# A change to a kernel

A Trainium2 kernel in Tile. Each change is traced through the code before it is run; then its result is given, and at the end why.

## The inputs

From the reference program:

~~~python
D_MODEL = 1024
BATCH = 1
SEQ = 512
DEPTH = 2
HEAD_DIM = 64
EPS = 1e-6
LRU_WIDTH = D_MODEL // 2
LRU_BLOCKS = 8
LRU_BLOCK = LRU_WIDTH // LRU_BLOCKS
LRU_CONV = 4
LRU_C = 8.0
SB_HEADS = 8
SB_WIDTH = SB_HEADS * HEAD_DIM
Q_BLOCK = 128
N_EVEN_SPLITS = 5
SWA_HEADS = D_MODEL // HEAD_DIM
SWA_KV_HEADS = 4
SWA_GROUP = SWA_HEADS // SWA_KV_HEADS
WINDOW = 128
D_FF = 2816
FFN_CONV = 3
N_EVEN = (DEPTH + 1) // 2
N_ODD = DEPTH // 2
N_A_LAYERS = DEPTH // 2
N_B_LAYERS = DEPTH - N_A_LAYERS
DIFF_HEADS = D_MODEL // (2 * HEAD_DIM)
DIL_GROUPS = ((128, 1), (512, 4), (2048, 16))
N_GROUPS = len(DIL_GROUPS)
DIL_HEADS = D_MODEL // HEAD_DIM
D_FF_2 = 4 * D_MODEL
ROPE_THETA = 10000.0
BLOCK = 128
LAM_STD = 0.1
_drawn_inputs = setup_inputs
def setup_inputs(seed=0):
    out = dict(first_inputs(seed))
    for name, value in second_inputs(seed + 1).items():
        if name != "x":
            out[name + "_2"] = value
    return out
def setup_inputs(seed=0):
    import zlib
    import numpy as np
    out = dict(_drawn_inputs(seed))
    spreads = {}
    factors = {'norm_mix_g': 6.274,
     'norm_ffn_g': 5.214,
     'ev_ba': 8.0,
     'ev_bx': 8.0,
     'ev_qn_g': 8.0,
     'ev_kn_g': 8.0,
     'od_qn_g': 8.0,
     'od_kn_g': 8.0,
     'od_sinks': 4.042,
     'ffn_conv_b': 6.882,
     'a_norm_2': 2.862,
     'a_q_gain_2': 5.462,
     'a_k_gain_2': 5.428,
     'a_lam_q1_2': 5.415,
     'a_lam_k1_2': 4.597,
     'a_sub_gain_2': 4.603,
     'kv_norm_2': 8.0,
     'kv_k_gain_2': 8.0,
     'b_norm_2': 8.0,
     'b_q_gain_2': 8.0,
     'm_norm_2': 2.729,
     'a_lam_q2_2': 3.791,
     'a_lam_k2_2': 2.979}
    for name, (base, spread) in spreads.items():
        noise = np.random.default_rng([zlib.crc32(name.encode()), seed]).standard_normal(out[name].shape)
        drawn = base * np.exp(spread * noise) if base else spread * noise
        out[name] = __import__('jax').numpy.asarray(drawn.astype(out[name].dtype))
    for name, factor in factors.items():
        out[name] = (out[name] * factor).astype(out[name].dtype)
    return out
~~~

## The kernel

This version passes the check below. Parts that the changes do not touch are left out, as marked.

~~~python
import heapq
import math
import numpy as np
import concourse.bass as bass
import concourse.tile as tile
from concourse import mybir
from concourse._compat import with_exitstack
F32 = mybir.dt.float32
F32R = mybir.dt.float32r
AF = mybir.ActivationFunctionType
ALU = mybir.AluOpType
AX = mybir.AxisListType
P = 128
S = 512
D = 1024
KC = 8
EPS = 1e-6
NEG = -1e30
FFN_C = 22
SC = 0.125
LAM_INIT = 0.8 - 0.6 * math.exp(-0.3 * 0)
VEC = {}
# ... lines 23 to 32 left out
NVEC = _n
ROW = {}
# ... lines 35 to 41 left out
NROW = _n
LAT = 0.15
SETS = {
# ... lines 45 to 50 left out
SET_OF = {f: k for k, (_, fs) in SETS.items() for f in fs}
class Op:
    __slots__ = ("eng", "cost", "fn", "tab", "lat", "task", "prio", "twin")
    def __init__(s, eng, cost, fn, tab=None, lat=LAT, prio=None):
        s.eng, s.cost, s.fn, s.tab, s.lat, s.prio = eng, cost, fn, tab, lat, prio
        s.twin = None
class Event:
    def __init__(s, flow):
        s.flow, s.done, s.wait = flow, False, []
    def set(s):
        if not s.done:
            s.done = True
            for t in s.wait:
                s.flow.at(s.flow.now, s.flow.step, t, None)
class Task:
    def __init__(s, gen, prio, done):
        s.gen, s.prio, s.done, s.left = gen, prio, done, 0
class Flow:
    def __init__(s, load_table):
        s.now, s.heap, s.n = 0.0, [], 0
        s.busy = dict.fromkeys("TVAGD", False)
        s.pend = {e: [] for e in "TVAGD"}
        s.free, s.waiting = {}, {}
        s.table, s.load_table = None, load_table
        s.alive = 0
    def at(s, t, fn, *a):
        s.n += 1
        heapq.heappush(s.heap, (t, s.n, fn, a))
    def event(s):
        return Event(s)
    def pool(s, name, n):
        s.free[name], s.waiting[name] = n, []
    def put(s, name, n=1):
        s.free[name] += n
        still = []
        for t, k, spare in s.waiting[name]:
            if s.free[name] >= k + spare:
                s.free[name] -= k
                s.at(s.now, s.step, t, None)
            else:
                still.append((t, k, spare))
        s.waiting[name] = still
    def spawn(s, gen, prio):
        t = Task(gen, prio, Event(s))
        s.alive += 1
        s.at(s.now, s.step, t, None)
        return t.done
    def step(s, t, _):
        while True:
# ... lines 100 to 122 left out
            for op in r + twins:
                op.task = t
                s.n += 1
                p = (P_ATT_T if op.eng == "T" and t.prio in (P_FIN, P_ATT) else t.prio) if op.prio is None else op.prio
                if op.eng == "T" and t.prio in (P_FIN, P_ATT):
                    s.at(s.now + LAG, s.push, (p, s.n, op))
                else:
# ... lines 130 to 134 left out
    def push(s, w):
        s.pend["T"].append(w)
        s.dispatch("T")
    def dispatch(s, e):
        q = s.pend[e]
        if not q or s.busy[e]:
            return
        if e == "A":
# ... lines 143 to 148 left out
        cost = op.cost
        if op.tab is not None and op.tab != s.table:
            s.table = op.tab
            s.load_table(SETS[op.tab][0])
# ... lines 153 to 157 left out
    def idle(s, e):
        s.busy[e] = False
        s.dispatch(e)
    def finish(s, op):
        t = op.task
        t.left -= 1
        if t.left == 0:
            s.step(t, None)
    def run(s):
        while s.heap:
            s.now, _, fn, a = heapq.heappop(s.heap)
            fn(*a)
        assert s.alive == 0, (s.alive, s.free, {k: len(v) for k, v in s.waiting.items()})
MORE = 2
LAG = 0.5
NA, NT, NWK, NW, NSP = 33, 14, 4, 6, 6
P_ADA, P_FETCH, NAD = 9, 9, 4
N0 = 3
CC = 7
P_LRU = 5
P_TAB = 1
NPJ, NPS, NPT, NPO = 3, 2, 2, 1
P_SOON, P_SECOND, P_LO2, P_LO, P_CRIT, P_ATT_T, P_MAIN, P_W, P_FIN, P_ATT, P_BG = 0.5, 0.7, 0.6, -1, 0, 1, 2, 3, 2.9, 5, 9
@with_exitstack
def body(ctx, tc, I, out, upto=8):
    nc = tc.nc
    T, V, A, G = nc.tensor, nc.vector, nc.scalar, nc.gpsimd
    ctx.enter_context(tc.manual_schedule())
    cp = ctx.enter_context(tc.tile_pool(name="cp", bufs=1))
    pools = {}
    for name, n in (("a", NA), ("t", NT), ("rp", 8), ("s", 24)):
        pools[name] = ctx.enter_context(tc.tile_pool(name=name, bufs=n))
    psp = ctx.enter_context(tc.tile_pool(name="ps", bufs=8, space=bass.MemoryType.PSUM))
# ... lines 191 to 195 left out
    BUFS = {"qr": 12, "ss": 4, "m0": 4, "p0": 4, "m1": 2, "p1": 2}
    def mk(pool, shape, dt=F32, tag=None):
        cnt[0] += 1
        return pools[pool].tile(list(shape), dt, tag=tag or pool, name=f"{pool}{cnt[0]}", bufs=BUFS.get(tag))
    def big(dt=F32, shape=(P, 2, S)):
        return mk("a", shape, dt)
    def tmp(n=S):
        return mk("t", (P, n))
    def small(n):
        return mk("s", (P, n))
    def bank():
        cnt[0] += 1
        return psp.tile([P, S], F32, tag="b", name=f"b{cnt[0]}")
    def const(name, shape, dt=F32):
        return cp.tile(list(shape), dt, tag=name, name=name)
    def size(ap):
        n = 1
        for d in ap.shape[1:]:
            n *= d
        return n
    def ve(n, fast=False):
        return (0.52 if fast else 1.04) * n * 1e-3 + 0.07
    def ptr(*s):
        return 0.06 * sum(not isinstance(v, float) for v in s)
    def tt(o, a, b, op, prio=None):
        return Op("V", ve(size(o)), lambda: V.tensor_tensor(o, a, b, op), prio=prio)
    def tts(o, a, b, op):
        return Op("V", 1.9e-3 * size(o) + 0.05, lambda: V.tensor_tensor(o, a, b, op))
    def stt(o, a, sc, b, op0, op1, prio=None):
        return Op("V", ve(size(o)) + ptr(sc), lambda: V.scalar_tensor_tensor(o, a, sc, b, op0, op1), prio=prio)
    def ts(o, a, s1, s2, op0, op1=None, fast=True):
        if op1 is None:
            return Op("V", ve(size(o), fast) + ptr(s1), lambda: V.tensor_scalar(o, a, s1, None, op0))
        return Op("V", ve(size(o), fast) + ptr(s1, s2), lambda: V.tensor_scalar(o, a, s1, s2, op0, op1))
    def vcopy(o, a, fast=True):
        return Op("V", ve(size(o), fast), lambda: V.tensor_copy(o, a))
    def red(o, a):
        return Op("V", ve(size(a)), lambda: V.tensor_reduce(o, a, AX.X, ALU.add))
    def recip(o, a):
        return Op("V", 6.4e-3 * size(o) + 0.07, lambda: V.reciprocal(o, a))
    def maxmask(o, a, mask, mx):
        return Op("V", ve(size(o)), lambda: V.tensor_tensor_reduce(
            out=o, in0=a, in1=mask, scale=1.0, scalar=-3e38, op0=ALU.add, op1=ALU.max, accum_out=mx))
    def act(o, a, f, bias=None, scale=1.0, accum=None, prio=None):
        kw = {}
        if bias is not None:
            kw["bias"] = bias
        if accum is not None:
            kw["accum_out"] = accum
        c = 0.83e-3 * size(o) + 0.07 + 0.09 * (not isinstance(scale, float)) + 0.09 * (accum is not None) + 0.12 * (bias is not None)
        return Op("A", c, lambda: A.activation(o, a, f, scale=scale, **kw), tab=SET_OF.get(f.name), prio=prio)
    def acopy(o, a, prio=None):
        return Op("A", 0.83e-3 * size(o) + 0.07, lambda: A.copy(o, a), prio=prio)
    def either(a, b):
        a.twin, b.twin = b, a
        return a
    def copy(o, a):
        return either(acopy(o, a), vcopy(o, a, fast=False))
    def dma(o, a, mb):
        return Op("D", mb * 2.9, lambda: nc.sync.dma_start(o, a), lat=2.2)
    def mm(cost, *args, lat=0.0):
        def go():
            for o, l, r, st, sp in args:
                T.matmul(o, l, r, start=st, stop=sp)
        return Op("T", cost, go, lat=lat)
    def tr(pairs, lat=LAT):
        def go():
            for o, a in pairs:
                T.transpose(o, a, ident)
        return Op("T", 0.109 * len(pairs), go, lat=lat)
    def fr(n):
        return n / 2400 + 0.0133
    fr_ = fr
    def f4(n):
        return max(0.222, n / 600 + 0.0133)
    def f4h(n):
        return max(0.21, n / 1200 + 0.03)
# ... lines 273 to 292 left out
    def vv(name, j=None):
        o, w = VEC[name]
        return vec[:, o : o + w] if j is None else vec[:, o + j : o + j + 1]
    def rr(name, a=0, n=None):
        o, w = ROW[name]
        n = w - a if n is None else n
        return row[:, o + a : o + a + n]
    def mod(l, s):
        return mods[l][:, s * 8 : s * 8 + 8]
    def bc(ap, n):
        return ap.unsqueeze(2).to_broadcast([P, ap.shape[1], n])
    def rep(ap, n):
        return ap.unsqueeze(1).to_broadcast([P, n, ap.shape[1]])
    class Meeting:
        def __init__(s, n):
            s.n, s.e = n, ev()
        def meet(s):
            s.n -= 1
            if s.n == 0:
                s.e.set()
            yield s.e
    class Latch:
        def __init__(s, n, then):
            s.n, s.then = n, then
        def hit(s):
            s.n -= 1
            if s.n == 0:
                s.then()
    class Unit:
        def __init__(s, key, src, shape, gain):
            s.key, s.src, s.shape, s.gain, s.at = key, src, shape, gain, len(plan)
            s.ready, s.left, s.hi, s.lo = ev(), 2, [None, None], [None, None]
        def w(s, k, cols):
            kc, m = s.shape
            h, k = divmod(k, kc // 2)
            o = k * m
            return s.hi[h][:, o + cols.start : o + cols.stop], s.lo[h][:, o + cols.start : o + cols.stop]
        def free(s):
            put("a", 4)
            put("w", 2)
    plan = []
    def plan_w(key, src, kc=8, gain=None):
        plan.append(Unit(key, src.rearrange("p k m -> p (k m)"), (kc, 2048 // kc), gain))
    def weights():
        for i, u in enumerate(plan):
            for h in range(2):
                yield ("w", 1)
                yield ("a", 3, 0 if i - taken[0] < 2 else NSP)
                spawn(load(u, h), P_W)
# ... lines 342 to 358 left out
    def take(key):
        u = plan[taken[0]]
        taken[0] += 1
        assert u.key == key, (u.key, key)
        yield u.ready
        return u
    class Fm:
        def __init__(s):
            s.n, s.hi, s.lo, s.ready = 0, [], [], []
        def grow(s):
            s.n += 1
            s.hi.append(big(F32R))
            s.lo.append(big(F32R))
            s.ready += [[ev(), ev()] for _ in range(2)]
        def h(s, k):
            return s.hi[k // 2][:, k % 2, :]
        def l(s, k):
            return s.lo[k // 2][:, k % 2, :]
        def free(s):
            put("a", 2 * s.n)
    def fm(n):
        yield ("a", n)
        x = Fm()
        for _ in range(n // 2):
            x.grow()
        return x
    HALF = (slice(0, 256), slice(256, 512))
    def mm3(ps, whi, wlo, hh, hl, first, last):
        n = size(hh)
        return mm(3 * fr(n), (ps, whi, hh, first, False), (ps, whi, hl, False, False), (ps, wlo, hh, False, last))
    kind_of = {}
    ANY = ("pj", "ps", "po")
    def getps(*kinds):
        kinds = kinds or ("pj",)
        kind = next((n for n in kinds if fl.free[n] > 0), kinds[0])
        yield (kind, 1)
        b = bank()
        kind_of[id(b)] = (kind, b)
        return b
    def putps(b):
        put(kind_of.pop(id(b))[0])
    def wt(u, k, j):
        return u.w(k, slice(j * P, (j + 1) * P))
    def proj_fm(u, j, x, ks, k0=0, sl=slice(0, S), kinds=()):
        ps = yield from getps(*kinds)
        for n, k in enumerate(ks):
            for hf in range(2):
                if sl.start < HALF[hf].stop and sl.stop > HALF[hf].start:
                    yield x.ready[k0 + k][hf]
            yield mm3(ps[:, sl], *wt(u, k, j), x.h(k0 + k)[:, sl], x.l(k0 + k)[:, sl], n == 0, n == len(ks) - 1)
        return ps
# ... lines 410 to 425 left out
    def zeros(ps, r):
        return mm(fr(S), (ps, zr, r, True, False))
    def units_k(x, u, release=False):
        yield from u.begin()
        w = yield from take(u.key)
        pss = []
        for tp in range(2):
            pss.append((yield from getps(*ANY)))
        for k in range(8):
            for tp in range(2):
                yield x.ready[k][tp]
                if k == 0:
                    yield zeros(pss[tp], x.h(0))
                for t in range(2):
                    o = pss[tp][:, t * 256 : (t + 1) * 256]
                    tok = slice((2 * tp + t) * P, (2 * tp + t + 1) * P)
                    hh, hl = x.h(k)[:, tok], x.l(k)[:, tok]
                    wh, wl = w.w(k, slice(0, 256))
                    yield mm(3 * fr(256), (o, hh, wh, False, False), (o, hh, wl, False, False), (o, hl, wh, False, k == 7 and t == 1))
            if release and k % 2:
                put("a", 2)
        w.free()
        for tp in range(2):
            spawn(u.fin(pss[tp], tp), P_FIN)
        return u.dst
    def proj_tm(u, x, tpair, kinds=()):
        ps = yield from getps(*kinds)
        for t in range(2):
            o = ps[:, t * 256 : (t + 1) * 256]
            tok = slice((2 * tpair + t) * P, (2 * tpair + t + 1) * P)
            for k in range(8):
                yield x.ready[k][tpair]
                hh, hl = x.h(k)[:, tok], x.l(k)[:, tok]
                wh, wl = u.w(k, slice(0, 256))
                yield mm(3 * fr(256), (o, hh, wh, k == 0, False), (o, hh, wl, False, False), (o, hl, wh, False, k == 7))
        return ps
    def rsqrt(y, s, w1, w2, scale=1.0):
        yield [act(w1, s, AF.Ln, bias=eps[:], scale=scale), ts(w2, s, -0.5 * scale, -0.5 * EPS, ALU.mult, ALU.add)]
        yield act(y, w1, AF.Exp, scale=-0.5)
        yield tt(w1, y, w2, ALU.mult)
        yield tt(w1, w1, y, ALU.mult)
        yield stt(y, w1, 1.5, y, ALU.add, ALU.mult)
    def xnorm(hf, xready, r, rdone):
        sl = HALF[hf]
        yield ("t", 2)
        acc, q = tmp(256), tmp(S)
        for k in range(KC):
            yield xready[k][hf]
            if k == 0:
                yield act(acc, xs[k][:, sl], AF.Square)
            else:
                qq = q[:, (k % 2) * 256 : (k % 2) * 256 + 256]
                yield act(qq, xs[k][:, sl], AF.Square)
                yield tt(acc, acc, qq, ALU.add)
        yield ("pt", 1)
        ps = bank()
        yield mm(f4(256), (ps[:, :256], ones, acc, True, True), lat=LAT)
        yield from rsqrt(r[:, sl], ps[:, :256], q[:, :256], q[:, 256:])
        put("pt")
        put("t", 2)
        rdone.set()
    def xnorm_all(xready, rdone):
        yield ("t", 3)
        acc, q = tmp(), [tmp(), tmp()]
        dst = lambda k: q[k % 2] if k else acc
        for k in range(KC):
            yield xready[k][0]
            ops = [act(dst(k), xs[k], AF.Square)]
            if k > 1:
                ops.append(tt(acc, acc, dst(k - 1), ALU.add))
            yield ops
        yield tt(acc, acc, dst(KC - 1), ALU.add)
        yield ("pt", 1)
        ps = bank()
        yield mm(f4(S), (ps, ones, acc, True, True), lat=LAT)
        yield from rsqrt(rstd, ps, q[0], q[1])
        put("pt")
        put("t", 3)
        rdone.set()
    def h_chunk(x, k, hf, r, g, sh=None):
        sl = HALF[hf]
        yield ("t", 1)
        t = tmp(256)
        hi, lo = x.h(k)[:, sl], x.l(k)[:, sl]
        yield stt(t, xs[k][:, sl], g[:, k : k + 1], r[:, sl], ALU.mult, ALU.mult)
        if sh is None:
            yield acopy(hi, t)
            yield tt(lo, t, hi.bitcast(F32), ALU.subtract, prio=P_LO2 if hf else P_LO)
        else:
            yield act(hi, t, AF.Identity, bias=sh[:, k : k + 1])
            yield stt(lo, t, sh[:, k : k + 1], hi.bitcast(F32), ALU.add, ALU.subtract, prio=P_LO2 if hf else P_LO)
        put("t")
        x.ready[k][hf].set()
    rstd = const("rstd", (P, S))
    def norm_h(x, hf, xready, g, sh=None, pre=None):
        done = ev()
        spawn(xnorm(hf, xready, rstd, done), P_SECOND if hf else P_CRIT)
        yield done
        if pre is not None:
            yield pre
        for k in range(KC):
            spawn(h_chunk(x, k, hf, rstd, g, sh), P_SECOND if hf else P_CRIT)
    class Input:
        def __init__(s, g, sh=None, pre=None, special=None):
            s.begun, s.special, s.args = ev(), special, (g, sh, pre)
            after_[0] = s
        def begin(s):
            s.xready = xr_[0]
            spawn(s.go(), P_CRIT)
        def go(s):
            s.x = yield from fm(KC)
            s.begun.set()
            if s.special is not None:
                yield from s.special(s.x, s.xready)
                return
            for hf in range(2):
                spawn(norm_h(s.x, hf, s.xready, *s.args), P_CRIT)
        def get(s):
            yield s.begun
            return s.x
    after_ = [None]
    def residual(ps, m, sl, g, done, perm=False):
        if perm:
            xv = xs[m].rearrange("p (b j r) -> p b r j", b=4, r=4)[:, sl.start // P : sl.stop // P]
            yield tt(xv, xv, ps[:, sl].rearrange("p (b r j) -> p b r j", r=4, j=32), ALU.add)
        elif g is None:
            yield tt(xs[m][:, sl], ps[:, sl], xs[m][:, sl], ALU.add)
        else:
            yield stt(xs[m][:, sl], ps[:, sl], g[:, m : m + 1], xs[m][:, sl], ALU.mult, ALU.add)
        putps(ps)
        done.set()
    def add_proj(u, x, k0, g, j0=0, nj=None, perm=False):
        kc, m = u.shape
        for j in range(m // P):
            ps = yield from proj_fm(u, j, x, range(kc), k0)
            spawn(residual(ps, j0 + j, slice(0, S), g, ev(), perm), P_FIN)
        u.free()
    def add_half(u, hf, x, k0, g, ready=None, j0=0, perm=False, kinds=()):
        kc, m = u.shape
        for j in range(m // P):
            ps = yield from proj_fm(u, j, x, range(kc), k0, HALF[hf], kinds)
            spawn(residual(ps, j0 + j, HALF[hf], g, ev() if ready is None else ready[j0 + j][hf], perm), P_CRIT)
    def add_both(us, hf, g, ready, perm=False):
        sl = slice(0, S) if hf is None else HALF[hf]
        hs = range(2) if hf is None else (hf,)
        for m0 in range(0, KC, 2):
            pss = []
            for i, (u, x, k0) in enumerate(us):
                kc = u.shape[0]
                for j in range(2):
                    if i == 0:
                        last = us[-1][1]
                        pss.append((yield from getps(*(ANY if last.n and all(last.ready[-1][h].done for h in hs) else ()))))
                    for k in range(kc):
                        for h in hs:
                            yield x.ready[k0 + k][h]
                        yield mm3(pss[j][:, sl], *wt(u, k, m0 + j), x.h(k0 + k)[:, sl], x.l(k0 + k)[:, sl],
                                  i == 0 and k == 0, i == len(us) - 1 and k == kc - 1)
            for j in range(2):
                done = ev() if ready is None else ready[m0 + j][hf]
                spawn(residual(pss[j], m0 + j, sl, g, done, perm), P_FIN if hf is None else P_CRIT)
    def add_last(us, g):
        r = xr_[0] = new_ready()
        after_[0].begin()
        for hf in range(2):
            yield from add_both(us, hf, g, r)
        for u, _, _ in us:
            u.free()
    def add_last2(wide, pair, g):
        r = xr_[0] = new_ready()
        after_[0].begin()
        for hf in range(2):
            sl = HALF[hf]
            for i, (u, x, k0, j0) in enumerate(pair):
                if hf == 0:
                    u = yield from take(u)
                    pair[i] = (u, x, k0, j0)
                nj = u.shape[1] // P
                step = nj if hf == i == 0 and wide else 2
                for ja in range(0, nj, step):
                    pss = []
                    ops = [(v, k, j0, xk + k, y) for v, y, xk in wide for k in range(v.shape[0])]
                    ops += [(u, k, 0, k0 + k, x) for k in range(u.shape[0])]
                    for n, (v, k, jj, kk, y) in enumerate(ops):
                        for j in range(step):
                            if n == 0:
                                pss.append((yield from getps(*ANY)))
                            yield y.ready[kk][hf]
                            yield mm3(pss[j][:, sl], *wt(v, k, jj + ja + j), y.h(kk)[:, sl], y.l(kk)[:, sl], n == 0, n == len(ops) - 1)
                            if n == len(ops) - 1:
                                spawn(residual(pss[j], j0 + ja + j, sl, g, r[j0 + ja + j][hf]), P_CRIT)
        for u in [v[0] for v in wide] + [v[0] for v in pair]:
            u.free()
    def new_ready():
        return [[ev(), ev()] for _ in range(KC)]
    moddone = {(l, s): ev() for l in range(2) for s in range(6)}
    ada_jobs = [(0, [2]), (0, [3, 4]), (0, [5]), (1, [0, 1]), (1, [2, 3]), (1, [4, 5])]
    def ada_half(l, s, hf, done):
        raws, got = [None] * 4, [ev() for _ in range(4)]
        def fetch():
            if l == 0:
                yield ("ad", 4)
                yield ("a", 4)
            for kq in range(4):
                if l == 1:
                    yield ("ad", 1)
                    yield ("a", 1)
                raws[kq] = big()
                yield Op("D", 1.45, lambda: nc.sync.dma_start(raws[kq], I["ada"][s - 2 if l == 0 else 4 + s, hf, kq]), lat=0.0)
                got[kq].set()
        spawn(fetch(), P_FETCH)
        if l == 0:
            for k in range(0, KC, 2):
                yield got[k // 2]
            yield from ada_rows(raws, s * 8 + hf * 4)
            put("a", 4)
            put("ad", 4)
            done.hit()
            return
        yield got[0]
        yield ("t", 1)
        acc = tmp()
        for k in range(KC):
            yield got[k // 2]
            raw = raws[k // 2][:, k % 2, :]
            if k == 0:
                yield ts(acc, raw, silu_c[:, 0:1], None, ALU.mult)
            else:
                yield stt(acc, raw, silu_c[:, k : k + 1], acc, ALU.mult, ALU.add, prio=P_ADA)
            if k % 2 == 1:
                put("a")
                put("ad")
        spawn(ada_fold(acc, s * 32 + hf * 16, done), P_FIN)
    def ada_rows(raws, o):
        yield ("pt", 1)
        ps = bank()
        yield mm(2.0, *[(ps[k % 4 * 32 : k % 4 * 32 + 32, :], silu32[:, k, :], raws[k // 2][:, k % 2, :], k < 4, k > 3) for k in range(KC)], lat=LAT)
        yield ("t", 1)
        rows = tmp()
        yield acopy(rows, ps)
        yield mm(4 * 0.222, *[(ps[:, i : i + 1], rows[:, i * P : i * P + P], one1, True, True) for i in range(4)], lat=LAT)
        put("t")
        b = VEC["ada_b0"][0] + o
        yield tt(mods[0][:, o : o + 4], ps[:, :4], vec[:, b : b + 4], ALU.add)
        put("pt")
    def ada_fold(acc, o, done):
        yield ("t", 1)
        w = tmp()
        yield Op("V", 0.6, lambda: V.transpose(w, acc))
        yield red(adap[:, o : o + 16], w.rearrange("p (b q) -> p b q", q=32))
        put("t", 2)
        done.hit()
    def ada_finish(l, segs):
        s0, n = segs[0], 8 * len(segs)
        if l == 0:
            if 4 in segs:
                yield stt(acol[0, 4], mod(0, 4), 1.0, vv("gf0"), ALU.add, ALU.mult)
            for s in segs:
                moddone[0, s].set()
            return
        late = ev()
        fl.at(fl.now + 15.0, late.set)
        yield late
        yield ("pt", 1)
        ps = bank()
        yield mm(1.0, *[(ps[:, :n], sel4[:, i, :], adap[:, s0 * 32 + i : s0 * 32 + 4 * n : 4], i == 0, i == 3) for i in range(4)], lat=LAT)
        o = VEC[f"ada_b{l}"][0] + s0 * 8
        yield tt(mods[l][:, s0 * 8 : s0 * 8 + n], ps[:, :n], vec[:, o : o + n], ALU.add)
        put("pt")
        for s in segs:
            if s in (1, 4):
                yield stt(acol[l, s], mod(l, s), 1.0, vv("gm1" if s == 1 else "gf1"), ALU.add, ALU.mult)
        for s in segs:
            moddone[l, s].set()
    def ada_bg():
        yield const_done
        halves = []
        for l, segs in ada_jobs:
            done = Latch(2 * len(segs), lambda l=l, segs=segs: spawn(ada_finish(l, segs), P_CRIT))
            halves += [(l, s, hf, done) for s in segs for hf in range(2)]
        def share():
            for l, s, hf, done in halves:
                yield from ada_half(l, s, hf, done)
        spawn(share(), P_FIN)
    class Tok:
        def __init__(s, t):
            s.t, s.ready = t, [ev(), ev()]
            s.r = [None, None]
    def fin_qk(ps, tp, dst, isq, gain, rope, dup):
        yield const_done
        yield ("t", 2)
        sq, t = tmp(), tmp()
        r, ss, w1, w2 = (mk("s", (P, 8), tag="qr") if isq else small(8)), small(8), small(8), small(8)
        v3 = lambda a: a.rearrange("p (h d) -> p h d", d=64)
        first = [act(sq, ps, AF.Square)]
        if rope is not None:
            C, Sn = rope
            yield first[0]
            ops = []
            for b in range(2):
                o = slice(4 * b, 4 * b + 4)
                ops.append(tt(v3(t)[:, o], v3(ps)[:, o], rep(C[:, 2 * tp + b, :], 4), ALU.mult))
            yield [red(ss, v3(sq))] + ops
            ops = []
            for b in range(2):
                o = slice(4 * b, 4 * b + 4)
                pr = v3(ps)[:, o].rearrange("p h (t d) -> p h t d", t=2)[:, :, ::-1, :]
                ops.append(tt(v3(sq)[:, o].rearrange("p h (t d) -> p h t d", t=2), pr,
                              Sn[:, 2 * tp + b, :].rearrange("p (t d) -> p t d", t=2).unsqueeze(1).to_broadcast([P, 4, 2, 32]), ALU.mult))
            yield ops
            putps(ps)
            yield tt(t, t, sq, ALU.add)
            yield from rsqrt(r, ss, w1, w2, scale=1.0 / 64)
            if not isq:
                yield tt(v3(t), v3(t), bc(r, 64), ALU.mult)
        elif isq:
            yield [first[0], acopy(t, ps)]
            putps(ps)
            yield red(ss, v3(sq))
            yield from rsqrt(r, ss, w1, w2, scale=1.0 / 64)
        else:
            yield [first[0], acopy(t, ps)]
            putps(ps)
            yield red(ss, v3(sq))
            yield from rsqrt(r, ss, w1, w2, scale=1.0 / 64)
            yield tt(v3(t), v3(t), bc(r, 64), ALU.mult)
        if isq:
            yield ts(r, r, SC, None, ALU.mult)
            dst.r[tp] = r
        tk = slice(tp * 256, tp * 256 + 256)
        out = copy if gain is None else (lambda o, a: act(o, a, AF.Identity, scale=gain))
        if not dup:
            yield ("pt", 1)
            pt = bank()
            yield tr([(pt[:, (c * 2 + b) * P : (c * 2 + b + 1) * P], t[:, b * 256 + c * P : b * 256 + (c + 1) * P])
                      for c in range(2) for b in range(2)])
            yield out(dst.t[:, :, tk], pt.rearrange("p (c t) -> p c t", c=2))
            put("pt")
        else:
            yield ("a", 1)
            d = big(shape=(P, 1024))
            d4 = d.rearrange("p (h u d) -> p h u d", u=2, d=64)
            yield [acopy(d4[:, :, 0], v3(t)), vcopy(d4[:, :, 1], v3(t), fast=False)]
            for c2 in range(2):
                yield ("pt", 1)
                pt = bank()
                yield tr([(pt[:, (c * 2 + b) * P : (c * 2 + b + 1) * P], d[:, (b * 4 + c2 * 2 + c) * P : (b * 4 + c2 * 2 + c + 1) * P])
                          for c in range(2) for b in range(2)])
                yield out(dst.t[c2][:, :, tk], pt.rearrange("p (c t) -> p c t", c=2))
                put("pt")
            put("a")
        put("t", 2)
        dst.ready[tp].set()
    def fin_v(ps, tp, dst):
        yield copy(dst.t[:, 2 * tp : 2 * tp + 2, :], ps.rearrange("p (t d) -> p t d", t=2))
        putps(ps)
        dst.ready[tp].set()
    class QK:
        def __init__(s, key, isq=False, gain=None, rope=None, dup=False):
            s.key, s.a = key, (isq, gain, rope, dup)
        def begin(s):
            dup = s.a[3]
            yield ("a", 2 if dup else 1)
            s.dst = Tok([big(), big()] if dup else big())
        def fin(s, ps, tp):
            return fin_qk(ps, tp, s.dst, *s.a)
    class Vu:
        def __init__(s, key):
            s.key = key
        def begin(s):
            yield ("a", 1)
            s.dst = Tok(big(shape=(P, 4, 256)))
        def fin(s, ps, tp):
            return fin_v(ps, tp, s.dst)
    def units(x, *us):
        w = {}
        for tp in range(2):
            for n, u in enumerate(us):
                if tp == 0:
                    yield from u.begin()
                    w[n] = yield from take(u.key)
                ps = yield from proj_tm(w[n], x, tp, ANY if len(us) > 1 else ())
                spawn(u.fin(ps, tp), P_FIN)
                if tp == 1:
                    w[n].free()
        return [u.dst for u in us] if len(us) > 1 else us[0].dst
    def singly(x, us):
        dst = []
        for u in us:
            dst.append((yield from units(x, u)))
        return dst
    def qk_unit(key, x, **kw):
        return units(x, QK(key, **kw))
    def v_unit(key, x):
        return units(x, Vu(key))
    def worker(jobs):
        yield ("wk", 1)
        while jobs:
            yield from jobs.pop(0)
        put("wk")
    def start_workers(jobs, n):
        for _ in range(n):
            spawn(worker(jobs), P_ATT)
    def to_fm(ot, blk, y, c0, after=None):
        yield ("pt", 1)
        pt = bank()
        yield tr([(pt[:, (c * 2 + b) * P : (c * 2 + b + 1) * P], ot[:, c, (blk + b) * P : (blk + b + 1) * P])
                  for c in range(2) for b in range(2)])
        sl = slice(blk * P, (blk + 2) * P)
        src = pt.rearrange("p (c t) -> p c t", c=2)
        yield from split(y, c0, sl, src)
        put("pt")
        for c in range(2):
            y.ready[c0 + c][blk // 2].set()
        if after is not None:
            after()
    def split(y, c0, sl, src):
        hi, lo = y.hi[c0 // 2][:, :, sl], y.lo[c0 // 2][:, :, sl]
        yield copy(hi, src)
        yield tt(lo, src, hi.bitcast(F32), ALU.subtract)
    def four_heads(mms, mk_, nk, mx, den, negm, pv, oput, r8=None, norm=None):
        yield ("t", 4)
        yield ("ps", 2)
        pss = [bank(), bank()]
        yield [mm(c, *a, lat=LAT) for c, a in mms(pss)]
        e = [tmp(), tmp()]
        sl = lambda i: slice((i // 2) * 256, (i // 2) * 256 + nk)
        yield [maxmask(e[i % 2][:, sl(i)], pss[i % 2][:, sl(i)], mk_, mx[:, i : i + 1]) for i in (0, 2, 1, 3)]
        put("ps", 2)
        yield from negm()
        yield [act(e[i % 2][:, sl(i)], e[i % 2][:, sl(i)], AF.Exp, bias=mx[:, i : i + 1], scale=SC if r8 is None else r8[:, i : i + 1],
                   accum=den[:, i : i + 1]) for i in range(4)]
        if norm is not None:
            yield from norm()
            yield [either(ts(e[i % 2][:, sl(i)], e[i % 2][:, sl(i)], den[:, i : i + 1], None, ALU.mult),
                          act(e[i % 2][:, sl(i)], e[i % 2][:, sl(i)], AF.Identity, scale=den[:, i : i + 1])) for i in (0, 2, 1, 3)]
        w = [tmp(), tmp()]
        for kb in range(nk // P):
            yield ("pt", 1)
            pt = bank()
            yield tr([(pt[:, n * P : (n + 1) * P], e[i % 2][:, (i // 2) * 256 + kb * P : (i // 2) * 256 + (kb + 1) * P])
                      for n, i in enumerate((0, 2, 1, 3))])
            yield copy(w[kb], pt)
            put("pt")
        yield ("po", 1)
        o = bank()
        nb = nk // P
        same = pv(0, 0) is None
        if same:
            yield mm(f4(256) * nb, *[(o[hp * 64 : hp * 64 + 64, :256], pv(kb, 4), w[kb][:, hp * 256 : hp * 256 + 256], kb == 0, kb == nb - 1)
                                     for kb in range(nb) for hp in range(2)], lat=LAT)
        else:
            yield mm(f4(P) * 2 * nb, *[(o[(i % 2) * 64 : (i % 2) * 64 + 64, (i // 2) * P : (i // 2 + 1) * P], pv(kb, i),
                                        w[kb][:, n * P : (n + 1) * P], kb == 0, kb == nb - 1)
                                       for c in range(2) for kb in range(nb) for n, i in ((c, 2 * c), (2 + c, 2 * c + 1))], lat=LAT)
# ... lines 881 to 883 left out
    def setup():
        G.memset(ones, 1.0 / D)
        G.memset(eps, EPS)
        G.memset(one1, 1.0)
        G.memset(silu32, 0.0)
        yield Op("D", 0.3, lambda: nc.sync.dma_start(vec, I["vec"]), lat=2.2)
        yield act(silu_c, vv("c"), AF.Silu)
        yield vcopy(silu32[:, :, 0:1], silu_c.unsqueeze(2))
        yield ts(zr, ones, 0.0, None, ALU.mult)
    const_done, decay_done = ev(), []
    def consts():
        for t_, n_, c in ((ident, "ident", 0.2), (sel4, "sel4", 0.8), (row, "row", 1.7), (mstrict, "mstrict", 0.2), (mcaus, "mcaus", 0.7),
                          (mband, "mband", 0.4), (mband_a, "mband_a", 0.4), (mdil, "mdil", 0.4)):
            yield Op("D", c, lambda t_=t_, n_=n_: nc.sync.dma_start(t_, I[n_]), lat=2.2 if n_ == "row" else 0.0)
        yield tt(gk0, vv("evq"), vv("evk"), ALU.mult)
        yield tt(gk1, vv("odq"), vv("odk"), ALU.mult)
        const_done.set()
# ... lines 901 to 965 left out
    def first_w(k, dst, ready):
        raw = big(shape=(P, 768))
        yield Op("D", 1.1, lambda: nc.sync.dma_start(raw, I["evfirst"][k]), lat=2.2)
        yield acopy(dst[0], raw)
        yield tt(dst[1], raw, dst[0].bitcast(F32), ALU.subtract)
        put("a")
        ready.set()
    def layer0_in():
        xl = new_ready()
        def after(e, gen):
            yield e
            yield from gen
        ready = spawn(setup(), P_CRIT)
        def load_x(i):
            yield Op("D", 1.45, lambda: nc.sync.dma_start(xt[:, 2 * i : 2 * i + 2, :], I["x"][:, 2 * i : 2 * i + 2, :]), lat=2.2)
            for k in (2 * i, 2 * i + 1):
                for hf in range(2):
                    xl[k][hf].set()
# ... lines 984 to 1010 left out
        for k in range(KC):
# ... lines 1012 to 1017 left out
            for m in range(3):
                ws = slice(m * 256, m * 256 + 256)
                for b in range(4):
                    tok = slice(b * P, b * P + P)
                    o = pss[2 * m + b // 2][:, (b % 2) * 256 : (b % 2) * 256 + 256]
                    hh, hl = x.h(k)[:, tok], x.l(k)[:, tok]
                    yield mm(3 * fr_(256), (o, hh, hi[:, ws], False, False), (o, hh, lo[:, ws], False, False), (o, hl, hi[:, ws], False, k == KC - 1 and b % 2 == 1))
            put("a", 2)
            put("fw")
# ... lines 1027 to 1035 left out
        def gelu(ps, c):
            yield ("t", 1)
            ges[c] = tmp()
            yield act(ges[c], ps, AF.Gelu_apprx_tanh)
            putps(ps)
            gready[c].set()
# ... lines 1042 to 1131 left out
        def heads(hh, q, k, v, y):
            fin = Latch(4, lambda: put("a", 3))
            def end(c, hf):
                y.ready[c][hf].set()
                fin.hit()
            done = [[Latch(2, lambda c=c, hf=hf: end(c, hf)) for hf in range(2)] for c in range(2)]
            for qb in range(4):
                for c in range(2):
                    jobs.append(sb_job(q, k, v, y, qb, c, done))
            start_workers(jobs, NWK)
        ys = []
        def pairs(i):
            u = yield from take(("evin", i))
            pss = []
            for j in range(2):
                pss.append((yield from proj_fm(u, j, x, range(8))))
            u.free()
            return pss
# ... lines 1150 to 1173 left out
    def out_quarters(key, ys, made=None, g=None, pre=None, perm=False, order=(0, 1, 2, 3)):
# ... lines 1175 to 1177 left out
        for n in (0, 2):
            us = []
            for i in order[n : n + 2]:
                u = yield from take((key, i))
                if made is not None and made[i] is not None:
                    yield made[i]
                us.append((u, ys[i], 0))
# ... lines 1185 to 1220 left out
            def then(i, pss):
                spawn(fin(pss[0], pss[1], cs[i], mids[cs[i] // 8]), P_FIN)
# ... lines 1223 to 1230 left out
        def down(p):
            for i in range(4):
                u = yield from take(("dn8", l, p, i))
                yield from add_proj(u, mids[p], 0, g, 2 * i)
            mids[p].free()
# ... lines 1236 to 1256 left out
        def fin(ps, c, mid):
            k = c % 8
            yield ("t", 2)
            t, q = tmp(), tmp()
            yield act(t, ps, AF.Relu)
            putps(ps)
            yield act(q, t, AF.Square)
            yield vcopy(mid.h(k), q)
            yield tt(mid.l(k), q, mid.h(k).bitcast(F32), ALU.subtract)
            put("t", 2)
            for hf in range(2):
                mid.ready[k][hf].set()
# ... lines 1269 to 1273 left out
            def then(i, pss):
                for j in range(2):
                    spawn(fin(pss[j], 2 * cs[i] + j, mids[cs[i] // 4]), P_FIN)
# ... lines 1277 to 1284 left out
        def down(p):
            for i in range(4):
                u = yield from take(("md", l, p, i))
                yield from add_proj(u, mids[p], 0, None, 2 * i)
            mids[p].free()
# ... lines 1290 to 1321 left out
            def mms(pss):
                for i in (0, 2, 1, 3):
                    hp = (i % 2) * 64
                    o0 = (i // 2) * 256
                    yield f4h(nk), [(pss[i % 2][:, o0 : o0 + nk], q.t[hp : hp + 64, i // 2, n * P : (n + 1) * P],
                                    kt[hp : hp + 64, g % 2, k0 : k0 + nk], True, True)]
            def negm():
                yield stt(mx, mx, -1.0, r8, ALU.mult, ALU.mult)
                yield tt(mx, mx, nsink[:, 4 * g : 4 * g + 4], ALU.min)
                yield tt(es, mx, rr("sink", 4 * g, 4), ALU.add)
                yield act(es, es, AF.Exp)
            def norm():
                yield tt(den, den, es, ALU.add)
                yield recip(den, den)
            def oput(o):
                yield from split(y, 0, slice(n * P, (n + 1) * P), o[:, :256].rearrange("p (c t) -> p c t", c=2))
# ... lines 1338 to 1342 left out
            def end():
                put("a")
                kvl.hit()
            fin = Latch(2, end)
            def half(i):
                for c in range(2):
                    y.ready[c][i].set()
                fin.hit()
# ... lines 1351 to 1417 left out
        def heads(u, q, k, v):
            fin = Latch(2, lambda: put("a", 3 if u == 3 else 1))
            ss = [mk("s", (P, 4), tag="ss") for _ in range(2)]
            normed = [ev(), ev()]
            done = [Latch(4, lambda i=i: spawn(norm(q, i, ss[i], normed[i]), P_ATT)) for i in range(2)]
            spawn(end(u, q, k, v, normed, fin), P_ATT)
            for qb in range(4):
                for hd in range(2):
                    jobs.append(job(q, k, v, qb, hd, ss, done))
            start_workers(jobs, NWK)
        def norm(q, hf, ss, normed):
            w1, w2, r = small(4), small(4), small(4)
            yield from rsqrt(r, ss, w1, w2, scale=1.0 / P)
            for i in range(4):
                o = q.t[:, i % 2, (2 * hf + i // 2) * P : (2 * hf + i // 2 + 1) * P]
                yield stt(o, o, r[:, i : i + 1], sg, ALU.mult, ALU.mult)
            normed.set()
        def end(u, q, k, v, normed, fin):
            if u == 3:
                ys[u] = yield from fm(2)
                made[u].set()
            else:
                yield normed[0]
                yield normed[1]
                ys[u].grow()
                made[u].set()
            for i in range(2):
                yield normed[i]
                spawn(to_fm(q.t, 2 * i, ys[u], 0, fin.hit), P_ATT)
# ... lines 1447 to 1469 left out
    def in3(x, xready):
        nd = [ev(), ev()]
        for hf in range(2):
            spawn(xnorm(hf, xready, rstd, nd[hf]), P_SECOND if hf else P_CRIT)
        for k in range(KC):
            for hf in range(2):
                spawn(h_perm(x, k, "p (b r j) -> p b r j", nd, hf, hf + 1), P_SECOND if hf else P_CRIT)
        yield from ()
    def layer3(x, tabs):
        pre0 = []
        jobs = []
        def job(mms_, mask, nk, m, d, n, r8, pv, ot, ready, done):
            for e in ready:
                yield e
            mx, den = m[:, n * 4 : n * 4 + 4], d[:, n * 4 : n * 4 + 4]
            rs = r8()
            def negm():
                yield stt(mx, mx, -1.0, rs, ALU.mult, ALU.mult)
            def oput(o):
                yield copy(ot[:, :, n * P : (n + 1) * P], o[:, :256].rearrange("p (c t) -> p c t", c=2))
            yield from four_heads(mms_, mask, nk, mx, den, negm, pv, oput, rs)
            done.hit()
# ... lines 1492 to 1496 left out
                def mms(pss, n=n, nk=nk, ks=ks):
                    for i in (0, 2, 1, 3):
                        hp, c, o_ = (i % 2) * 64, i // 2, (i // 2) * 256
                        yield f4h(nk), [(pss[i % 2][:, o_ : o_ + nk], q.t[hp : hp + 64, c, n * P : (n + 1) * P], k.t[hp : hp + 64, c, ks : ks + nk], True, True)]
# ... lines 1501 to 1504 left out
        def group12(t1, t2, o1, m1, d1, fin):
            done = Latch(4, lambda: (put("a", 3), fin.set()))
            for n in range(4):
                def mms(pss, n=n):
                    sl = slice(n * P, (n + 1) * P)
                    for i in (0, 2, 1, 3):
                        hp, c, o_ = (i % 2) * 64, i // 2, (i // 2) * 256
                        yield 2 * f4h(P), [(pss[i % 2][:, o_ + j * P : o_ + (j + 1) * P], t[0].t[hp : hp + 64, c, sl], t[1].t[hp : hp + 64, c, sl], True, True)
                                     for j, t in enumerate((t1, t2))]
                rd = [t.ready[n // 2] for t in t1 + t2]
                jobs.append(job12(mms, m1, d1, n, t1[0], t2[0], lambda kb, i, n=n: (t1, t2)[kb][2].t[:, n, i * 64 : i * 64 + 64], o1, rd, done))
            start_workers(jobs, NWK)
        def job12(mms_, m, d, n, q1, q2, pv, ot, ready, done):
            for e in ready:
                yield e
            mx, den = m[:, n * 4 : n * 4 + 4], d[:, n * 4 : n * 4 + 4]
            def negm():
                yield ts(mx, mx, -SC, None, ALU.mult)
            def oput(o):
                yield copy(ot[:, :, n * P : (n + 1) * P], o[:, :256].rearrange("p (c t) -> p c t", c=2))
            yield from four_heads(mms_, mdil, 256, mx, den, negm, pv, oput, None)
            done.hit()
        def both(a, b):
            def go():
                yield a
                yield b
            return spawn(go(), P_ATT)
        def regroup(src, tag, e, done):
            yield e
            dst = mk("s", (P, 32), tag=tag)
            v = lambda t, i, j: t[32 * i : 32 * i + 32, :].rearrange("p (u n) -> p u n", u=2)[:, :, 4 * j : 4 * j + 4]
            for b in range(4):
                yield [(acopy if r_ % 2 else vcopy)(v(dst, b, r_), v(src, r_, b)) for r_ in range(4)]
            done.append(dst)
# ... lines 1539 to 1559 left out
        def join(o0, o1, y, c, fin):
            yield ("t", 1)
            ta = tmp()
            yield tts(ta.rearrange("p (b j r) -> p b r j", b=4, r=4), o0[:, c].rearrange("p (b r j) -> p b r j", b=4, r=4),
                     o1[:, c].rearrange("p (r b j) -> p b r j", b=4, r=4), ALU.add)
            yield acopy(y.h(c), ta)
            yield tt(y.l(c), ta, y.h(c).bitcast(F32), ALU.subtract)
            put("t")
            for hf in range(2):
                y.ready[c][hf].set()
            fin.hit()
# ... lines 1571 to 1584 left out
        def unit(g, hq, kind):
            if kind == "v":
                return Vu(nat(g, hq, kind))
            return QK(nat(g, hq, kind), isq=(kind == "q" and g == 0), rope=tabs[g, kind])
        x2 = Fm()
        def second():
            for k in range(0, KC, 2):
                yield ("a", 2)
                x2.grow()
                for kk in (k, k + 1):
                    spawn(h_perm(x2, kk, "p (r b j) -> p b r j", []), P_FIN)
# ... lines 1596 to 1614 left out
        for hq in range(4):
            o0, md0, p0, e0 = pre0[hq]
            t = []
            for g in (1, 2):
                for e in tab1 + tab2 * (g - 1):
                    yield e
                k = yield from (units_k if g == 1 and hq == 0 else units)(x, unit(g, hq, "k"))
                q = yield from units(x, unit(g, hq, "q"))
                v = yield from units(x, unit(g, hq, "v"))
# ... lines 1624 to 1632 left out
    def tabs0(tabs):
        for kind, src in (("k", "kk"), ("q", "bq")):
            d = []
            yield from rope_tab(1, rr(src, 0, 64), d)
            tabs[0, kind] = d
    def tab12(tabs, g, kind):
        d = []
        yield from rope_tab(2, rr("kk" if kind == "k" else "bq", g * 64, 64), d)
        tabs[g, kind] = d
# ... lines 1642 to 1645 left out
    def plan_ffn(l):
        up = lambda a, b: [plan_w(("gu", l, c), I["gu"][l, c]) for c in range(a, b)]
        up(0, 9)
        for p in range(2):
            for i in range(4):
                plan_w(("dn8", l, p, i), I["dn8"][l, p, i])
            up(9 + 8 * p, 17 if p == 0 else 22)
        plan_w(("dn2", l, 0), I["dn2"][l, 0], 2)
        for i in range(2):
            plan_w(("dn4", l, i), I["dn4"][l, i], 4)
    def plan_mlp(l):
        up = lambda a, b: [plan_w(("mu", l, c), I["mu"][l, c]) for c in range(a, b)]
        up(0, 5)
        for p in range(3):
            for i in range(4):
                plan_w(("md", l, p, i), I["md"][l, p, i])
            up(4 * p + 5, min(4 * p + 9, 16))
        for h in range(2):
            for i in range(2):
                plan_w(("md4", l, h, i), I["md4"][l, h, i], 4)
# ... lines 1666 to 1677 left out
    def plan3(g, hq):
        plan_w(("kvw", g * 4 + hq), I["kvw"][g * 4 + hq], gain=vv("kvn"))
        plan_w(("bwq", g * 4 + hq), I["bwq"][g * 4 + hq], gain=vv("bn"))
        plan_w(("kvw", 12 + g * 4 + hq), I["kvw"][12 + g * 4 + hq], gain=vv("kvn"))
# ... lines 1682 to 1689 left out
    def store(k, hf):
        yield xr_[0][k][hf]
        yield Op("D", 0.4, lambda: nc.sync.dma_start(out[:, k, HALF[hf]], xs[k][:, HALF[hf]]), lat=2.0)
    class Output:
        def begin(s):
            for hf in range(2):
                for k in range(KC):
                    spawn(store(k, hf), P_MAIN)
# ... lines 1698 to 1703 left out
        def following(n, *a, **kw):
            after_[0] = Output()
            return Input(*a, **kw) if upto > n else None
# ... lines 1707 to 1742 left out
def units(w):
    k, m = w.shape
    return np.ascontiguousarray(w.reshape(k // P, P, m // 256, 256).transpose(2, 1, 0, 3))
def kunits(w, kc):
    k, m = w.shape
    return np.ascontiguousarray(w.reshape(k // (P * kc), kc, P, m).transpose(0, 2, 1, 3))
def m512(w):
    return np.ascontiguousarray(w.reshape(4, P, 2, 512).transpose(2, 1, 0, 3))
def cols(v):
    return v.reshape(-1, P).T
def prep(i):
# ... lines 1754 to 1756 left out
    vecs = {
# ... lines 1758 to 1760 left out
        "evq": np.tile(f["ev_qn_g"][0], 2)[:, None], "evk": np.tile(f["ev_kn_g"][0], 2)[:, None],
        "odq": np.tile(f["od_qn_g"][0], 2)[:, None], "odk": np.tile(f["od_kn_g"][0], 2)[:, None],
# ... lines 1763 to 1834 left out
def kernel(**inputs):
# ... lines 1836 to 1840 left out
    I = {}
    for n, v in arrays.items():
        I[n] = nc.dram_tensor(f"in_{n}_dram", v.shape, mybir.dt.from_np(v.dtype), kind="ExternalInput").ap()
    out = nc.dram_tensor("out_0_dram", (P, KC, S), F32, kind="ExternalOutput").ap()
# ... lines 1845 to 1850 left out
~~~

## The check

Each version is built for the chip and then run in the instruction-level simulator with its race detector on. The run must end, and the outputs must be finite and agree with the reference within bounds. A version can fail by a data race, a semaphore race, a deadlock, NaN or inf, wrong values, a read of memory that it has not written, or a refusal by the build. The simulator fills memory that was never written with NaN and refuses most reads of bytes that still belong to an earlier tile. Tile gives a tile its slot at its first write; tiles of one tag take their slots in the order in which the code first writes them, while other ready work may be reordered; a deadlock over slots is found when the kernel is built.

## Change 1, to the kernel above

~~~diff
--- before.py
+++ after.py
@@ -623,18 +623,18 @@
     def ada_half(l, s, hf, done):
         raws, got = [None] * 4, [ev() for _ in range(4)]
         def fetch():
-            if l == 0:
+            if l == 0 and s < 5:
                 yield ("ad", 4)
                 yield ("a", 4)
             for kq in range(4):
-                if l == 1:
+                if l == 1 or s == 5:
                     yield ("ad", 1)
                     yield ("a", 1)
                 raws[kq] = big()
                 yield Op("D", 1.45, lambda: nc.sync.dma_start(raws[kq], I["ada"][s - 2 if l == 0 else 4 + s, hf, kq]), lat=0.0)
                 got[kq].set()
         spawn(fetch(), P_FETCH)
-        if l == 0:
+        if l == 0 and s < 5:
             for k in range(0, KC, 2):
                 yield got[k // 2]
             yield from ada_rows(raws, s * 8 + hf * 4)
~~~

### Trace

1. There is one hunk, in `ada_half`, with three tests changed.
   - `if l == 0 and s < 5` before `yield ("ad", 4)` / `yield ("a", 4)`: segment 5 of layer 0 no longer takes four slots at once.
   - `if l == 1 or s == 5`: that segment takes one "ad" and one "a" per quarter.
   - `if l == 0 and s < 5` before `ada_rows`: that segment skips the PE path and falls into the code with `acc`, silu_c and `ada_fold`. Buffers touched: raws (pool "a"), one or two "t" tiles, `adap`, and by omission `mods[0]`.

2. Which trips change? `ada_jobs` holds `(0, [2]), (0, [3, 4]), (0, [5])`, then the layer 1 jobs. Only (0, 5, hf 0) and (0, 5, hf 1) change route. For l = 1 the middle test was already true and the others false, so nothing moves there.

3. Do the counts balance? For s = 5 the fetch takes 1 + 1 for kq = 0..3, four of each. The consumer loop runs k = 0..7 and does `put("a")` and `put("ad")` at k = 1, 3, 5, 7, four of each. With NAD = 4 the quarters can all be in flight. `acc` takes one "t", `ada_fold` takes one more, and `put("t", 2)` returns both. Counts close.

4. Is the source address right? The index is still `s - 2 if l == 0 else 4 + s`, so s = 5 reads `I["ada"][3, hf, kq]`, as before. The tile is `big()`, (128, 2, 512) fp32, and `raws[k // 2][:, k % 2, :]` is (128, 512), the shape of `acc`. The scalar `silu_c[:, k : k + 1]` is a [P, 1] fp32 operand, legal on VectorE by the Trainium skill's VectorE page. `silu_c` is written in `setup` by the Silu, and `ada_bg` waits on `const_done`. That `const_done` itself follows `silu_c` is not visible in the printed lines, but layer 1 uses the same operand through tile tracking.

5. What does the new route write? For hf 0, `ada_fold(acc, 5 * 32 + 0, done)` writes `adap[:, 160:176]`; for hf 1, `adap[:, 176:192]`. Layer 1's s = 5 uses these same columns, so the indices fit. Does the early write harm layer 1? Layer 1's halves come later in the sequential `share`, and its `red` overwrites all 32 columns before `ada_finish(1, [4, 5])` runs behind its own Latch of 4 hits. The write-after-write falls on one engine in tracked tiles. This place closes.

6. Who turns `adap[:, 160:192]` into gates for layer 0? The Latch for (0, [5]) has n = 2 and is hit by both `ada_fold` calls, then spawns `ada_finish(0, [5])`. There the branch `if l == 0:` tests `4 in segs` (false for [5]), runs `moddone[0, s].set()` for s = 5, and returns. The matmul against `sel4` and the add into `mods[l][:, s0 * 8 : s0 * 8 + n]` stand after that return, so they never run for layer 0.

7. Who else writes `mods[0][:, 40:48]`? Before the change it was the last add in `ada_rows`: `tt(mods[0][:, o : o + 4], ps[:, :4], vec[:, b : b + 4], ALU.add)` with o = 40 and 44. `ada_rows` is now called from here only for s = 2, 3, 4, giving columns 16 to 39. Segments 0 and 1 are prepared elsewhere, in partly omitted lines. The four memsets in `setup` cover `ones`, `eps`, `one1` and `silu32`, not `mods`. So no printed line writes columns 40 to 47.

8. Are these columns read? `mod(l, s)` returns `mods[l][:, s * 8 : s * 8 + 8]`; segment 5 is the last of six modulation segments, and `down` in the ffn passes a gate `g` into `add_proj`, then `residual` computes `stt(xs[m][:, sl], ps[:, sl], g[:, m : m + 1], xs[m][:, sl], ALU.mult, ALU.add)`. The line that binds `g` is left out; segment 4 is the scale `acol[0, 4]` for the ffn norm, so segment 5 is its gate. The event is set, so nothing hangs; the read goes ahead.

9. What does the read return? The constant is a slot of its own, partly written by other segments, so it holds no earlier tile's data. The unwritten columns hold the simulator's NaN fill. NaN times the product plus x makes every `xs[m]` NaN after the layer 0 ffn, and it flows through all later layers.

10. Weighing: slots, indices and engines close; the certain fault on every schedule is the missing fold from `adap` into `mods[0][:, 40:48]`. It should surface as NaN from the gate in the residual; a report as a read of unwritten memory is the near alternative, and finite wrong values would need an unseen initial write.

Verdict before the run: it produces NaN or inf (chance of passing: 3 in 100).

### Result

The version read memory that it had not written, or went out of bounds.

~~~text
RuntimeError: Attempt to read data for sbuf tensor mod0_92 (id: 23) accessed memory that's uninitialized
~~~

## Trying a fix

Steps 6 and 7 of the trace already find it. The message's `mod0_92` is likely `mods[0]`, whose columns 40 to 47 lost their writer. `ada_finish(0, [5])` must run the `sel4` fold and the bias add before `moddone[0, 5]` is set, without layer 1's delay.

~~~diff
--- before.py
+++ after.py
@@ -678,5 +678,5 @@
     def ada_finish(l, segs):
         s0, n = segs[0], 8 * len(segs)
-        if l == 0:
+        if l == 0 and s0 < 5:
             if 4 in segs:
                 yield stt(acol[0, 4], mod(0, 4), 1.0, vv("gf0"), ALU.add, ALU.mult)
@@ -684,7 +684,8 @@
                 moddone[0, s].set()
             return
-        late = ev()
-        fl.at(fl.now + 15.0, late.set)
-        yield late
+        if l == 1:
+            late = ev()
+            fl.at(fl.now + 15.0, late.set)
+            yield late
         yield ("pt", 1)
         ps = bank()
~~~

For layer 0 and `[5]`, n is 8 and `adap[:, 160 + i : 192 : 4]` gives eight columns per matmul; their sum plus the `ada_b0` bias fills `mods[0][:, 40:48]` before the event. The fold holds one "pt" bank and returns it. Layer 1 rewrites those `adap` columns ten halves later. The remaining risk is a left-out reader of the gate that does not wait for `moddone[0, 5]`, or a slot deadlock in the changed order; both look unlikely. Chance of passing: 84 in 100.

The patched version passed the check.

The run confirms that the fold supplies the columns read; it was not run on a chip. The patch cures the fault and keeps the per-quarter slots. The try's "ten halves later" is a miscount: layer 1 rewrites each of these `adap` columns twelve halves later, and ten is the number of halves between the two segments. The cause's "without layer 1's delay" is no part of what `ada_finish` "must" do: that wait also ends before the event is set. Tying `mod0_92` to `mods[0]` rested on a left-out allocation.

## Why change 1 failed

The rule comes from the code's own protocol: `moddone[l, s]` may be set only after the operations that write that segment's final values into `mods[l]` have been issued, so that its readers come later in program order. Before the change `ada_rows` wrote layer 0's columns itself, with o = 40 and 44 for segment 5, ahead of `done.hit()`, so the early return in `ada_finish` was safe. A chip would use whatever bytes lie in the unwritten columns, so harm follows from the code (not run).

The trace in hindsight. The cause was reached, but the symptom was ranked wrongly. Steps 6 and 7 decided it, and the recount agrees. Step 9's "makes every `xs[m]` NaN" and step 10's "It should surface as NaN" are false: the simulator refused the read as uninitialized, so the run stopped there; step 10 kept that as "the near alternative". Step 8 rested on the left-out line that binds `g`, and step 9's "a slot of its own" on the left-out allocation of `mods`. The result settles that no unseen line had initialised the bytes read. It does not name the reading instruction. No second fault showed, and the pass of the patched version is consistent with the closed counts of steps 3 and 5.

To carry over. When a change moves one case from a path that writes the final result to a path that leaves partial sums, check that some code on the new path still performs the final write before the ready event is set, and look first at the completion function's branch for that case. A read of columns left unwritten may be refused at once by the simulator, before any NaN spreads.
